# A change to a kernel

A Trainium2 kernel in raw Bass. Each change is traced through the code before it is run; then its result is given, and at the end why.

## The inputs

From the reference program:

~~~python
D_MODEL = 1024
BATCH = 1
SEQ = 256
DEPTH = 1
DEC_BATCH = 8
DEC_SEQ = 8
PAST_LEN = 2048
PAGE_SIZE = 128
N_MEM = 256
D_A = D_MODEL // 2
CONV_A = 3
D_B = D_MODEL // 2
CONV_B = 31
N_XHEADS = 4
XHEAD_DIM = D_MODEL // 8
D_X = N_XHEADS * XHEAD_DIM
N_BRANCH = 3
D_IN = 3 * D_A + 2 * D_B + D_X + N_BRANCH * D_MODEL
N_EXPERTS = 32
TOP_K = 4
D_FF = D_MODEL
SWIGLU_LIMIT = 7.0
SWIGLU_ALPHA = 1.702
MOE_BLOCK = 128
EPS = 1e-5
kernel_name = 'hybrid_gatedconv_conformer_memxattn_moe_step'
_drawn_inputs = setup_inputs
def setup_inputs(seed: int = 0) -> dict:
    key = jax.random.key(seed)
    ks = jax.random.split(key, 40)
    D = D_MODEL
    L = DEPTH
    def nrm(k, shape, scale):
        return scale * jax.random.normal(k, shape, jnp.float32)
    return {
        'x_prompt': nrm(ks[0], (BATCH, SEQ, D), 1.0),
        'x_sample': nrm(ks[1], (DEC_BATCH, DEC_SEQ, D), 1.0),
        'mem_prompt': nrm(ks[2], (BATCH, N_MEM, D), 1.0),
        'state_conv_a': nrm(ks[3], (L, DEC_BATCH, CONV_A - 1, D_A), 1.0),
        'state_conv_b': nrm(ks[4], (L, DEC_BATCH, CONV_B - 1, D_B), 0.5),
        'cache_mem_k': nrm(ks[5], (L, DEC_BATCH, N_MEM, N_XHEADS, XHEAD_DIM), 1.0),
        'cache_mem_v': nrm(ks[6], (L, DEC_BATCH, N_MEM, N_XHEADS, XHEAD_DIM), 1.0),
        'norm_mix': 1.0 + nrm(ks[7], (L, D), 0.02),
        'w_in': nrm(ks[8], (L, D, D_IN), D ** -0.5),
        'w_conv_a': nrm(ks[9], (L, CONV_A, D_A), CONV_A ** -0.5),
        'w_out_a': nrm(ks[10], (L, D_A, D), D_A ** -0.5),
        'w_conv_b': nrm(ks[11], (L, CONV_B, D_B), CONV_B ** -0.5),
        'b_conv_b': nrm(ks[12], (L, D_B), 0.02),
        'ln_conv_b_g': 1.0 + nrm(ks[13], (L, D_B), 0.02),
        'ln_conv_b_b': nrm(ks[14], (L, D_B), 0.02),
        'w_out_b': nrm(ks[15], (L, D_B, D), D_B ** -0.5),
        'norm_mem': 1.0 + nrm(ks[16], (L, D), 0.02),
        'w_mem_kv': nrm(ks[17], (L, D, 2 * D_X), D ** -0.5),
        'w_out_x': nrm(ks[18], (L, D_X, D), D_X ** -0.5),
        'w_o': nrm(ks[19], (L, D, D), D ** -0.5),
        'norm_ffn': 1.0 + nrm(ks[20], (L, D), 0.02),
        'w_router': nrm(ks[21], (L, D, N_EXPERTS), D ** -0.5),
        'b_router': nrm(ks[22], (L, N_EXPERTS), 0.01),
        'w_gu': nrm(ks[23], (L, N_EXPERTS, D, 2 * D_FF), D ** -0.5),
        'b_gu': nrm(ks[24], (L, N_EXPERTS, 2 * D_FF), 0.01),
        'w_dn': nrm(ks[25], (L, N_EXPERTS, D_FF, D), D_FF ** -0.5),
        'b_dn': nrm(ks[26], (L, N_EXPERTS, D), 0.01),
        'norm_final': 1.0 + nrm(ks[27], (D,), 0.02),
    }
def setup_inputs(seed=0):
    import zlib
    import numpy as np
    out = dict(_drawn_inputs(seed))
    spreads = {}
    factors = {'ln_conv_b_b': 2.735,
     'norm_mem': 2.854,
     'b_router': 3.011,
     'b_gu': 8.0,
     'b_dn': 8.0,
     'norm_final': 9.64,
     'ln_conv_b_g': 2.717}
    for name, (base, spread) in spreads.items():
        noise = np.random.default_rng([zlib.crc32(name.encode()), seed]).standard_normal(out[name].shape)
        drawn = base * np.exp(spread * noise) if base else spread * noise
        out[name] = __import__('jax').numpy.asarray(drawn.astype(out[name].dtype))
    for name, factor in factors.items():
        out[name] = (out[name] * factor).astype(out[name].dtype)
    return out
~~~

## The kernel

This version passes the check below. Parts that the changes do not touch are left out, as marked.

~~~python
import concourse.bass as bass
from concourse import mybir
from contextlib import ExitStack
F32 = mybir.dt.float32
I32 = mybir.dt.int32
U32 = mybir.dt.uint32
ALU = mybir.AluOpType
ACT = mybir.ActivationFunctionType
AX = mybir.AxisListType
P = 128
D = 1024
KT = D // P
SEQ = 256
NS, LS = 8, 8
T = SEQ + NS * LS
TT = 3
ROWS = [P, P, T - 2 * P]
# ... lines 18 to 22 left out
NE, TOPK = 32, 4
# ... lines 24 to 26 left out
WIN, BLK = 128, 64
# ... lines 28 to 30 left out
Q = 4
# ... lines 32 to 39 left out
ZCOL = {"b": 0, "c": 512, "h": 1024, "val": 1536, "gate": 2048, "q": 2560,
# ... lines 41 to 46 left out
AT = {ec: m for m, ec in enumerate(STREAM)}
# ... lines 48 to 52 left out
PLACES = [(NMIX + i) % SLOTS for i in range(4)] + [SLOTS, SLOTS + 1] + [(NMIX + i) % SLOTS for i in (4, 5)]
BONUS = AT[(0, 3)]
# ... lines 55 to 61 stand in the diff
    return next((j for j in range(i - 1, -1, -1) if PLACE[j] == PLACE[i]), None)
def consumed(m):
# ... lines 64 to 69 left out
def moe_arrived(m, v):
    s = moe_slot(m)
    mixer = -(-(NMIX - s) // SLOTS) if s < SLOTS else 0
    turns = PLACE.count(s)
# ... lines 74 to 77 left out
def program(nc, a, o, ctx):
    def sb(name, shape, dt=F32):
        return ctx.enter_context(nc.sbuf_tensor(name, shape, dt))
    def sem(name):
        return ctx.enter_context(nc.semaphore(name))
    ring = sb("ring", [P, SLOTS, 4096])
    XX = sb("XX", [P, 2 * TT, D])
    X, XN = XX[:, 0:TT, :], XX[:, TT:2 * TT, :]
    arena = sb("arena", [P, 19872])
    PS = ctx.enter_context(nc.psum_tensor("PS", [P, 8, 512], F32))
    def view(at, *dims):
        n = 1
        for d in dims:
            n *= d
        v = arena[:, at:at + n]
        names = "abcdef"[:len(dims)]
        if len(dims) > 1:
            v = v.rearrange(f"p ({' '.join(names)}) -> p {' '.join(names)}",
                            **{names[i]: dims[i] for i in range(1, len(dims))})
        return v
# ... lines 98 to 122 left out
    xnf = XN[:, :, :].rearrange("p a b -> p (a b)")
# ... lines 124 to 128 left out
    xT = view(8192, KT, WIN)
    L = view(9216, TT, NE)
    top = view(9312, TT, 8)
# ... lines 132 to 144 stand in the diff
    maxi = view(9858, 2).bitcast(I32)
# ... lines 146 to 153 stand in the diff
    slots = view(14816, TT, TOPK, P)
# ... lines 155 to 175 stand in the diff
    ones = sb("ones", [P, P])
# ... lines 177 to 183 stand in the diff
    slotpos = sb("slotpos", [P, 2])
    CW = sb("CW", [P, CT, CA + CB + 3])
    nmem = sb("nmem", [P, KT])
# ... lines 187 to 190 left out
    ss = sb("ss", [P, 8])
# ... lines 192 to 205 left out
        sem(s) for s in ("nmix_in", "mem_in", "small_in", "state_in"))
# ... lines 207 to 221 left out
        sem(s) for s in ("mean_done", "centred", "squared", "var_done", "ln_std", "ln_scaled", "branchB"))
    sc_done, mx_ready, exp_done, p_ready = sem("sc_done"), sem("mx_ready"), sem("exp_done"), sem("p_ready")
    pt_done, pt_read, o_done, o_read = sem("pt_done"), sem("pt_read"), sem("o_done"), sem("o_read")
    o_rows_read, o_turned = sem("o_rows_read"), sem("o_turned")
    keys_turned = sem("keys_turned")
    y_done, gated, merged_ready, wo_done, x2_ready = (
        sem(s) for s in ("y_done", "gated", "merged_ready", "wo_done", "x2_ready"))
    ffn_sq, ffn_normed, ht_done, ht_read, logits_done = (
        sem(s) for s in ("ffn_sq", "ffn_normed", "ht_done", "ht_read", "logits_done"))
    top_ready, exp4, masks_ready, pos_done, cnt_done, cnt_ready, hot_ready = (
        sem(s) for s in ("top_ready", "exp4", "masks_ready", "pos_done", "cnt_done", "cnt_ready", "hot_ready"))
    first_done, wr_ready = sem("first_done"), sem("wr_ready")
    nffn_in, bias_in, h_out = (sem(s) for s in ("nffn_in", "bias_in", "h_out"))
    bdn_in, dense_ready, rg_done, rg_ready, bd_done, bd_added = (
# ... lines 236 to 255 stand in the diff
    x_s = a["x_sample"].rearrange("s l d -> (s l) d")
    def slot(n, k):
# ... lines 258 to 260 left out
    def moe_ring(m, k):
        return room(moe_slot(m)).rearrange("p (k n) -> p k n", k=k)
# ... lines 263 to 274 left out
    def _(sp):
# ... lines 276 to 278 left out
        def mixer_chunk(n):
# ... lines 280 to 282 left out
            if n == 0:
                half = w_in[:, :, ZCOL[name]:ZCOL[name] + 256]
                sp.dma_start(slot(n, KT)[:, :, 0:256], half).then_inc(first_half, 16)
                half = w_in[:, :, ZCOL[name] + 256:ZCOL[name] + 512]
# ... lines 287 to 328 left out
                sp.dma_start(o["new_a_prompt"][0, 0], outS[NEWQ:NEW, :]).then_inc(outs, 16)
        def expert_chunk(m):
# ... lines 331 to 337 stand in the diff
        def bonus_part(i):
            return sp.dma_start(spare[i], wgu[0, :, 6 + i, :])
# ... lines 340 to 375 left out
        for tt in range(2):
# ... lines 377 to 379 left out
        sp.dma_start(o["y_sample"].rearrange("s l d -> (s l) d"), final[0:ROWS[2], 2, :]).then_inc(outs, 16)
        sp.wait_ge(outs, 16 * (9 + NS))
    @block.gpsimd
    def _(pool):
# ... lines 384 to 389 left out
        nc.gpsimd.affine_select(out=ident[:], in_=ident[:], compare_op=ALU.not_equal, fill=1.0, base=0,
                                pattern=[[-1, P]], channel_multiplier=1).then_inc(consts, 1)
# ... lines 392 to 398 stand in the diff
                       channel_multiplier=0, allow_small_or_imprecise_dtypes=True).then_inc(consts, 1)
        nc.gpsimd.memset(extA[:, :, 0:PADA], 0.0)
        nc.gpsimd.memset(extB[:, :, 0:PADB], 0.0).then_inc(consts, 1)
        for lo, hi in ((0, 16), (16, CB)):
            pool.dma_start(rowsW[lo:hi, :], a["w_conv_b"][0, lo:hi]).then_inc(small_in, 16)
# ... lines 404 to 438 left out
        def window(v):
            pool.wait_ge(main["tg_ready"], v + 1)
            for e in range(0 if v else 2, NE):
                gather(v, e)
# ... lines 443 to 460 left out
    def _(act):
        act.dma_start(nmix[:], a["norm_mix"][0].rearrange("(p k) -> p k", p=P)).then_inc(nmix_in, 16)
        chain = [0]
        def link(ins):
            chain[0] += 1
            ins.then_inc(act_chain, 1)
            act.wait_ge(act_chain, chain[0])
        act.wait_ge(consts, 1)
        nc.scalar.activation(ss[:, 7:8], eps[:], ACT.Sqrt)
        for tt in range(TT):
# ... lines 471 to 475 left out
        for tt in range(TT):
# ... lines 477 to 536 left out
        SC = float(HD) ** -0.5
# ... lines 538 to 542 left out
        def exps(i, units, psum, dst):
            for u in range(units):
                last = nc.scalar.activation(dst[:, u, :], psum[:, u * MEM:(u + 1) * MEM], ACT.Exp,
                                            bias=mx[:, i, u:u + 1], scale=SC, accum_out=sm[:, i, u:u + 1])
# ... lines 547 to 607 left out
        act.wait_ge(merged_ready, 16)
# ... lines 609 to 622 stand in the diff
            r = ROWS[tt]
            for half in range(2) if tt == 2 else (1,):
# ... lines 625 to 670 stand in the diff
        nc.scalar.activation(xT[:, 4:8, :].rearrange("p k t -> p (k t)"), PS[:, 1, :], ACT.Copy).then_inc(main["xT_ready"], 1)
        for tt in range(TT):
            r = ROWS[tt]
            act.wait_ge(top_ready, tt + 1)
            nc.scalar.activation(EX[0:r, tt, :], L[0:r, tt, :], ACT.Exp, bias=ss[0:r, 4 + tt:5 + tt]).then_inc(exp4, 1)
        act.wait_ge(h_out, 48)
        act.wait_ge(main["xt_turned"], 1)
        for h in range(2):
# ... lines 679 to 690 stand in the diff
        for tt in range(TT):
            r = ROWS[tt]
            act.wait_ge(bd_added, tt + 1)
            link(nc.scalar.activation(gbuf[0:r].rearrange("p a b -> p (a b)"), X[0:r, tt, :], ACT.Square,
                                      accum_out=ss[0:r, tt:tt + 1]))
            nc.scalar.activation(ss[0:r, tt:tt + 1], ss[0:r, tt:tt + 1], ACT.Sqrt, bias=eps[0:r, :],
                                 scale=1.0 / D).then_inc(ffn_sq, 1)
    @block.vector
    def _(dve):
# ... lines 700 to 704 left out
        def link(ins):
            dve.wait_ge(dve_chain, tick(ins))
# ... lines 707 to 752 left out
        def conv(width, ext, zs, out, w0, pad, ct, bias_col, done):
            prev = None
            out_s = out[:, ct, SEQ:T].rearrange("p (s l) -> p s l", s=NS)
            for t in range(width):
                wt = CW[:, ct, w0 + t:w0 + t + 1]
                for dst, src in ((out[:, ct, 0:SEQ], ext[:, ct, t:t + SEQ]), (out_s, zs[:, :, t:t + LS])):
                    if t >= 1:
                        dve.wait_ge(dve_chain, chain[0] - 1)
                    if t == 0:
                        if bias_col is None:
                            ins = nc.vector.tensor_scalar(dst, src, wt, None, ALU.mult)
# ... lines 764 to 793 left out
        SC = float(HD) ** -0.5
# ... lines 795 to 877 left out
        def norm(tt):
            r = ROWS[tt]
            nc.vector.scalar_tensor_tensor(XN[0:r, tt, :], X[0:r, tt, :], rstd[0:r, tt:tt + 1], nffnB[0:r, :],
                                           ALU.mult, ALU.mult).then_inc(ffn_normed, 1)
        def turned(tt):
            r = ROWS[tt]
            dve.wait_ge(ht_done, 2 * tt + 1)
            nc.vector.tensor_copy(h2T[:, tt % 2, 0:4, 0:r], turn_half(tt, 0)).then_inc(ht_read, 1)
# ... lines 886 to 905 left out
        def counts():
# ... lines 907 to 955 left out
        for tt in range(TT):
            listing(tt)
        table_list(0)
        for tt in range(TT):
            r = ROWS[tt]
            dve.wait_ge(exp4, tt + 1)
            link(nc.vector.tensor_tensor(EX[0:r, tt, :], EX[0:r, tt, :], M[0:r, tt, :], ALU.mult))
            link(nc.vector.tensor_reduce(gden[0:r, tt:tt + 1], EX[0:r, tt, :], AX.X, ALU.add))
            link(nc.vector.reciprocal(gden[0:r, tt:tt + 1], gden[0:r, tt:tt + 1]))
# ... lines 965 to 976 stand in the diff
                return PS[:, 2 * tt + half, :] if tt < 2 else PS[64 * half:64 * half + r, 7, :]
            return PS[:, 6 - 2 * tt + half, :] if tt < 2 else PS[64 * half:64 * half + r, 6, :]
        def add_sums(tt, last):
            r = ROWS[tt]
            if tt < 2:
                x = X[:, tt, :].rearrange("p (a b) -> p a b", a=2)
                bank = (2 * tt) if last else 6 - 2 * tt
                return nc.vector.tensor_tensor(x, PS[:, bank:bank + 2, :], x, ALU.add)
            for h in range(2):
# ... lines 986 to 1028 stand in the diff
                nc.vector.tensor_scalar(gbuf[:], gbuf[:], LIMIT, None, ALU.min).then_inc(main["g_ready"], 1)
                dve.wait_ge(main["gu_read"], n)
                nc.vector.tensor_scalar(ubuf[:], ubuf[:], LIMIT, -LIMIT, ALU.min, ALU.max) \
                    .then_inc(main["u_clipped"], 1)
                dve.wait_ge(main["g_ready"], n)
                dve.wait_ge(main["u_clipped"], n)
                nc.vector.scalar_tensor_tensor(ubuf[:], ubuf[:], 1.0, gbuf[:], ALU.add, ALU.mult) \
# ... lines 1036 to 1055 stand in the diff
        def last_norm(tt):
            r = ROWS[tt]
            dve.wait_ge(ffn_sq, 7 + tt + 1)
            link(nc.vector.reciprocal(rstd[0:r, tt:tt + 1], ss[0:r, tt:tt + 1]))
            nc.vector.scalar_tensor_tensor(final[0:r, tt, :], X[0:r, tt, :], rstd[0:r, tt:tt + 1], normfin[0:r, :],
# ... lines 1061 to 1067 stand in the diff
            for tt in range(TT):
# ... lines 1069 to 1080 stand in the diff
        add_products(1)
        dve.wait_ge(fin_in, 16)
# ... lines 1083 to 1087 left out
    def _(pe):
        mm = nc.tensor.matmul
        def tr(out, in_):
            n = in_.shape[0]
            return nc.tensor.transpose(out, in_, ident[0:n, 0:n])
        pe.wait_ge(consts, 3)
        for tt in range(TT):
# ... lines 1095 to 1364 left out
        def place(tt):
# ... lines 1366 to 1372 left out
        def positions(tt):
            r = ROWS[tt]
            pe.wait_ge(masks_ready, tt + 1)
            mm(place(tt), before[0:r, 0:r], M[0:r, tt, :], start=False, stop=True).then_inc(pos_done, 1)
# ... lines 1377 to 1385 stand in the diff
            for tt in tiles:
                r = ROWS[tt]
# ... lines 1388 to 1403 left out
            last.then_inc(main["moved"], 1)
        def turn_places():
# ... lines 1406 to 1420 stand in the diff
        out_proj(1, range(4))
# ... lines 1422 to 1427 left out
        turn_rows(1)
# ... lines 1429 to 1436 stand in the diff
        positions_ahead(2)
        first_tokens(1, 0)
        positions(2)
        count(range(TT)).then_inc(cnt_done, 1)
        first_tokens(1, 1)
        first_tokens(2, 0).then_inc(first_done, 1)
        first_tokens(2, 1).then_inc(main["xt_turned"], 1)
# ... lines 1444 to 1459 left out
        def slots_used(v, e):
            if v == 0:
                return pe.value_load(cnti[0:1, e:e + 1], min_val=0, max_val=T)
        def gate_up(v, e, count, between):
            n = NE * v + e
            def products(c, b):
# ... lines 1466 to 1481 stand in the diff
                products(3, 1)
            for c in range(4):
                await_chunk(v, AT[(e, c)])
                if v == 0 and c == 2 and e < 2:
                    pe.wait_ge(main["xT_ready"], e + 1)
                if c < 2:
                    second_block(v, count, lambda: products(c, 1))
                    products(c, 0).then_inc(main["chunk_used"], 1)
                elif c == 2:
                    products(2, 0)
                else:
# ... lines 1493 to 1507 stand in the diff
            if n:
                pe.wait_ge(main["zs_ready"], n)
# ... lines 1510 to 1516 stand in the diff
            def both():
                products(0, 1)
                products(1, 1)
            await_chunk(v, AT[(e, 4)])
            products(0, 0)
            await_chunk(v, AT[(e, 5)])
            second_block(v, count, both)
            products(1, 0).then_inc(main["dn_done"], 1)
        def token_sum(tt, half, last):
            r = ROWS[tt]
            if last:
                return PS[:, 2 * tt + half, :] if tt < 2 else PS[64 * half:64 * half + r, 7, :]
            return PS[:, 6 - 2 * tt + half, :] if tt < 2 else PS[64 * half:64 * half + r, 6, :]
        def bias_sum(tt):
            pe.wait_ge(bdn_in, 32)
# ... lines 1532 to 1558 stand in the diff
        def await_chunk(v, m):
            if m == BONUS:
# ... lines 1561 to 1571 stand in the diff
                    pe.wait_ge(main["xT_half"], 1)
                else:
                    pe.wait_ge(main["xT_ready"], n + 1)
                def between(c):
                    if n == 0 and c == 0:
# ... lines 1577 to 1639 stand in the diff
        "norm_mem", "w_mem_kv", "w_out_x", "w_o", "norm_ffn", "w_router", "b_router", "w_gu", "b_gu", "w_dn", "b_dn",
        "norm_final"]
_OUTS = [("y_prompt", (1, SEQ, D)), ("y_sample", (NS, LS, D)), ("new_a_prompt", (1, 1, PADA, CH)),
         ("new_b_prompt", (1, 1, PADB, CH)), ("new_k", (1, 1, MEM, HEADS, HD)), ("new_v", (1, 1, MEM, HEADS, HD)),
         ("new_a_sample", (1, NS, PADA, CH)), ("new_b_sample", (1, NS, PADB, CH))]
def kernel(**inputs):
# ... lines 1646 to 1650 left out
    arrays, ins, outs = {}, {}, {}
    for name in _INS:
        x = _np.ascontiguousarray(inputs[name])
        arrays[f"in_{name}"] = x
        ins[name] = nc.dram_tensor(f"in_{name}", x.shape, _mybir.dt.from_np(x.dtype), kind="ExternalInput").ap()
    for name, shape in _OUTS:
        outs[name] = nc.dram_tensor(f"out_{name}", shape, _mybir.dt.float32, kind="ExternalOutput").ap()
# ... lines 1658 to 1660 left out
~~~

## The check

Each version is built for the chip and then run in the instruction-level simulator with its race detector on. The run must end, and the outputs must be finite and agree with the reference within bounds. A version can fail by a data race, a semaphore race, a deadlock, NaN or inf, wrong values, a read of memory that it has not written, or a refusal by the build. The simulator fills memory that was never written with NaN and refuses most reads of bytes that still belong to an earlier tile.

## Change 1, to the kernel above

~~~diff
--- before.py
+++ after.py
@@ -55,7 +55,8 @@
 RINGED = [m for m in range(NCH) if m != BONUS]
 TURN = {m: i for i, m in enumerate(RINGED)}
 PLACE = [PLACES[i % RING] for i in range(len(RINGED))]
-GROUPS = NE - 1
+PAIRS = NE // 2
+LATE = NE - 2
 def moe_slot(m):
     return PLACE[TURN[m]]
 def before_it(i):
@@ -132,13 +133,16 @@
     idxf = view(9336, TT, 8)
     idxu = view(9360, TT, 8).bitcast(U32)
     M = view(9384, TT, NE)
-    R = view(9480, TT, NE)
-    EX = view(9576, TT, NE)
+    R_AT, EX_AT = 9480, 9576
+    R = view(R_AT, TT, NE)
+    EX = view(EX_AT, TT, NE)
     R8 = view(9672, TT, 8)
     R8i = view(9696, TT, 8).bitcast(I32)
     lowi = view(9720, TT, 8).bitcast(I32)
     slotf = view(9744, TT, 8)
     slotw = view(9768, TT, 8)
+    pairf = view(9888, PAIRS)
+    pairi = view(9904, PAIRS).bitcast(I32)
     cntf = view(9792, NE)
     cnti = view(9824, NE).bitcast(I32)
     maxf = view(9856, 2)
@@ -146,8 +150,8 @@
     gden = view(9872, TT)
     hits = view(9984, TOPK, NE)
     listed = view(10112, NE)
-    gbuf = view(10208, 2, 512)
-    ubuf = view(11232, 2, 512)
+    gbuf = view(10208, 4, 256)
+    ubuf = view(11232, 4, 256)
     TG = [view(12256 + Q * NE * i, Q, NE).bitcast(I32) for i in range(2)]
     TG1 = view(12512, 1).bitcast(I32)
     h2T = view(12768, 2, KT, P)
@@ -155,21 +159,21 @@
     hot = view(17120, 2, P)
     spare = [view(10208, 2 * D), view(12768, 2 * D)]
     entries = view(16352, TT, TOPK, NE)
-    junk2 = view(8192, D)
+    grouped = [view(8192, KT, P), view(17376, KT, P)]
     RG = xnf[:, 640:640 + 2 * T].rearrange("p (g t) -> p g t", g=2)
     GT = RG[:, 1, :]
-    GD, POS = view(16352, TT, Q, NE), view(16736, TT, Q, NE)
+    GD, POS = (xnf[:, at:at + TT * Q * NE].rearrange("p (t i e) -> p t i e", t=TT, i=Q) for at in (0, 2560))
     bdn = XN[:, 1, 512:D]
     picks = view(19424, TT, TOPK, NE)
-    sbuf = view(12768, 2, 512)
-    actT = view(13792, 2, 4, P)
+    sbuf = view(12768, 4, 256)
+    actT = view(13792, KT, P)
     XG = [view(15328, D), view(18400, D)]
-    Zs = view(16352, 2, 512)
-    bias = view(17376, 2, 512)
-    spread = XN[:, 2, :].rearrange("p (g n) -> p g n", g=2)
+    Zs = view(16352, 2, D)
+    bias = sb("bias", [P, 2, 256])
+    spread = XN[:, 2, 0:512].rearrange("p (g n) -> p g n", g=2)
     nffnB = view(18400, D)
-    RGs = sb("RGs", [P, 2, T])
-    W = [sb("W", [P, 2, T])[:], xnf[:, 0:2 * T].rearrange("p (b t) -> p b t", b=2)]
+    RGs = xnf[:, 0:2 * T].rearrange("p (g t) -> p g t", g=2)
+    W = sb("W", [P, 2, T])
     normfin = XG[0]
     final = X
     ident = sb("ident", [P, P])
@@ -177,7 +181,8 @@
     onesC = sb("onesC", [P, P])
     before = sb("before", [P, P])
     iota_e = sb("iota_e", [P, NE])
-    iota_r = sb("iota_r", [P, NE])
+    iota_rr = sb("iota_r", [P, NE + 1])
+    iota_r = iota_rr[:, 0:NE]
     iota_s = sb("iota_s", [P, WIN])
     worth = sb("worth", [P, TT])
     skip = sb("skip", [P, 1])
@@ -236,20 +241,21 @@
         sem(s) for s in ("bdn_in", "dense_ready", "rg_done", "rg_ready", "bd_done", "bd_added"))
     fin_in, fin_out = sem("fin_in"), sem("fin_out")
     tg1_ready = sem("tg1_ready")
+    regrouped, first_used, pairs_ready = sem("regrouped"), sem("first_used"), sem("pairs_ready")
     names = ("chunk_used", "spread_ready", "g_added", "u_clipped", "gathered0", "gathered1", "xt_turned", "xT_half", "xT_ready", "gu_done", "g_ready", "gu_read", "sig_done",
-             "prod", "act_ready", "ta_done", "actT_ready", "dn_done", "zs_ready", "rows_spread", "w_ready", "tok_done", "tok_added",
+             "prod", "act_ready", "actT_ready", "dn_done", "zs_ready", "zs_crossed", "rows_spread", "w_ready", "tok_done", "tok_added",
              "shifted", "listed", "table_done", "tg_ready", "list_ready", "moved")
     main = {s: sem(s) for s in names}
     bonus_in = sem("bonus_in")
     first_half = sem("first_half")
     h_rows = nc.dram_tensor("h_rows", (T, D), F32, kind="Internal").ap()
     h_quarters = h_rows.rearrange("t (i c) -> (t i) c", i=Q)
-    b_gu = a["b_gu"][0].rearrange("e (g h n) -> e g h n", g=2, h=2)
+    b_gu = a["b_gu"][0].rearrange("e (g q n) -> e g q n", g=2, q=4)
     w_in = a["w_in"][0].rearrange("(p k) n -> p k n", p=P)
     w_kv = a["w_mem_kv"][0].rearrange("(p k) n -> p k n", p=P)
     w_o = a["w_o"][0].rearrange("(t p) n -> p t n", p=P)
     wgu = a["w_gu"][0].rearrange("e (p k) n -> e p k n", p=P)
-    wdn = a["w_dn"][0].rearrange("e (h p j) n -> e h p j n", h=2, p=P)
+    wdn = a["w_dn"][0].rearrange("e (p j) n -> e p j n", p=P)
     ck = a["cache_mem_k"][0].rearrange("s (b m) h (i d) -> i m s h b d", m=32, i=4)
     cv = a["cache_mem_v"][0].rearrange("s (m p) h d -> p s m (h d)", p=P)
     x_p = a["x_prompt"][0].rearrange("(t p) d -> p t d", p=P)
@@ -331,7 +337,7 @@
             e, c = STREAM[m]
             if c < 4:
                 return sp.dma_start(moe_ring(m, 2), wgu[e, :, 2 * c:2 * c + 2, :])
-            return sp.dma_start(moe_ring(m, 4), wdn[e, c - 4])
+            return sp.dma_start(moe_ring(m, 4), wdn[e, :, 4 * (c - 4):4 * (c - 3), :])
         def free(v, m):
             name, per_window, count = consumed(m)
             sp.wait_ge(main[name], per_window * v + count)
@@ -392,7 +398,7 @@
         nc.gpsimd.affine_select(out=before[:], in_=before[:], compare_op=ALU.is_gt, fill=0.0, base=0,
                                 pattern=[[1, P]], channel_multiplier=-1)
         nc.gpsimd.iota(iota_e[:], [[1, NE]], base=0, channel_multiplier=0, allow_small_or_imprecise_dtypes=True)
-        nc.gpsimd.iota(iota_r[:], [[512, NE]], base=1024, channel_multiplier=0, allow_small_or_imprecise_dtypes=True)
+        nc.gpsimd.iota(iota_rr[:], [[512, NE + 1]], base=1024, channel_multiplier=0, allow_small_or_imprecise_dtypes=True)
         nc.gpsimd.iota(worth[:], [[P, TT]], base=-SKIP, channel_multiplier=1,
                        allow_small_or_imprecise_dtypes=True)
         nc.gpsimd.iota(iota_s[:].rearrange("p (s g f) -> p s g f", s=Q, f=4), [[32, Q], [1, 8], [8, 4]], base=0,
@@ -609,14 +615,14 @@
         act.wait_ge(y_done, 24)
         act.dma_start(nffnB[:], a["norm_ffn"].partition_broadcast(P)).then_inc(nffn_in, 16)
         for q in range(4):
-            act.dma_start(bias[32 * q:32 * q + 32], b_gu[:, :, q // 2, :]).then_inc(bias_in, 16)
+            act.dma_start(bias[32 * q:32 * q + 32], b_gu[:, :, q, :]).then_inc(bias_in, 16)
         def keep_rows(tt):
             rows = h_rows[tt * P:tt * P + ROWS[tt], :]
             act.dma_start(rows, XN[0:ROWS[tt], tt, :]).then_inc(h_out, 16)
         def norm(tt):
             r = ROWS[tt]
             act.wait_ge(x2_ready, tt + 1)
-            link(nc.scalar.activation(junk2[0:r, :], X[0:r, tt, :], ACT.Square, accum_out=ss[0:r, tt:tt + 1]))
+            link(nc.scalar.activation(XN[0:r, tt, :], X[0:r, tt, :], ACT.Square, accum_out=ss[0:r, tt:tt + 1]))
             nc.scalar.activation(ss[0:r, tt:tt + 1], ss[0:r, tt:tt + 1], ACT.Sqrt, bias=eps[0:r, :],
                                  scale=1.0 / D).then_inc(ffn_sq, 1)
         def turned(tt):
@@ -625,46 +631,49 @@
                 act.wait_ge(ht_done, 2 * tt + half + 1)
                 nc.scalar.activation(h2T[:, tt % 2, 4 * half:4 * half + 4, 0:r], turn_half(tt, half), ACT.Copy) \
                     .then_inc(ht_read, 1)
-        norm(0)
-        turned(0)
-        act.wait_ge(ffn_normed, 1)
-        keep_rows(0)
-        norm(1)
-        turned(1)
-        act.wait_ge(ffn_normed, 2)
-        keep_rows(1)
-        norm(2)
-        turned(2)
-        act.wait_ge(ffn_normed, 3)
-        keep_rows(2)
+        def regroup(tt):
+            r = ROWS[tt]
+            act.wait_ge(ffn_normed, tt + 1)
+            if tt == 2:
+                act.wait_ge(first_used, 1)
+            nc.scalar.activation(grouped[tt % 2][0:r], XN[0:r, tt, :].rearrange("p (q k) -> p k q", k=KT), ACT.Copy) \
+                .then_inc(regrouped, 1)
+            keep_rows(tt)
+        for tt in range(TT):
+            norm(tt)
+            turned(tt)
+            regroup(tt)
         def move_second():
             act.wait_ge(main["xt_turned"], 2)
             nc.scalar.activation(xT[:, 0:4, :].rearrange("p k t -> p (k t)"), PS[:, 6, :], ACT.Copy).then_inc(main["xT_half"], 1)
             nc.scalar.activation(xT[:, 4:8, :].rearrange("p k t -> p (k t)"), PS[:, 7, :], ACT.Copy).then_inc(main["xT_ready"], 1)
         def keep_places():
             act.wait_ge(rg_done, 1)
-            nc.scalar.activation(RG[:, 0, :], PS[:, 4, 0:T], ACT.Copy)
-            nc.scalar.activation(RG[:, 1, :], PS[:, 5, P:P + T], ACT.Copy)
-            nc.scalar.activation(slotpos[:], PS[:, 5, P + T:P + T + 2], ACT.Copy).then_inc(rg_ready, 1)
+            nc.scalar.activation(RG[:, 0, :], PS[:, 6, 0:T], ACT.Copy)
+            nc.scalar.activation(RG[:, 1, :], PS[:, 7, P:P + T], ACT.Copy)
+            nc.scalar.activation(slotpos[:], PS[:, 7, P + T:P + T + 2], ACT.Copy).then_inc(rg_ready, 1)
         def move_out(v, e):
             n = NE * v + e
+            own, other = slice(BLK * (e % 2), BLK * (e % 2) + BLK), slice(BLK * (1 - e % 2), BLK * (2 - e % 2))
             act.wait_ge(main["dn_done"], n + 1)
-            if n:
-                act.wait_ge(main["tok_done"], TT * (GROUPS * v + min(e, NE - 2)))
-            nc.scalar.activation(Zs[:], PS[:, 4:6, :], ACT.Copy).then_inc(main["zs_ready"], 1)
-        def window(v):
-            for e in range(NE):
+            if n > 1 and e % 2 == 0:
+                act.wait_ge(main["tok_done"], TT * (n // 2))
+            straight = nc.scalar.activation(Zs[own, :, 512 * (e % 2):512 * (e % 2) + 512], PS[own, 4:6, :], ACT.Copy)
+            if e < NE - 1:
+                straight = nc.scalar.activation(Zs[own, :, 512 * (1 - e % 2):512 * (2 - e % 2)], PS[other, 4:6, :], ACT.Copy)
+            straight.then_inc(main["zs_ready"], 1)
+        def window(v, lo, hi):
+            for e in range(lo, hi):
                 if v == 0 and e == 0:
+                    move_second()
+                if v == 0 and e == 2:
                     keep_places()
-                    move_second()
                 act.wait_ge(main["g_ready"], NE * v + e + 1)
                 nc.scalar.activation(sbuf[:], gbuf[:], ACT.Sigmoid, scale=ALPHA).then_inc(main["sig_done"], 1)
                 if e >= 1:
                     move_out(v, e - 1)
-                act.wait_ge(main["ta_done"], NE * v + e + 1)
-                nc.scalar.activation(actT[:].rearrange("p b j t -> p b (j t)"), PS[:, 6:8, :], ACT.Copy) \
-                    .then_inc(main["actT_ready"], 1)
-            move_out(v, NE - 1)
+            if hi == NE:
+                move_out(v, NE - 1)
         act.wait_ge(first_done, 1)
         nc.scalar.activation(xT[:, 0:4, :].rearrange("p k t -> p (k t)"), PS[:, 0, :], ACT.Copy).then_inc(first_moved, 1)
         act.wait_ge(main["xt_turned"], 1)
@@ -679,12 +688,18 @@
             act.dma_start(bdn[NE * h:NE * (h + 1), :], a["b_dn"][0][:, 512 * h:512 * (h + 1)]).then_inc(bdn_in, 16)
         act.wait_ge(cnt_ready, 1)
         most = act.value_load(maxi[0:1, 0:1], min_val=0, max_val=T)
-        window(0)
+        def over_window(w):
+            window(w, 0, NE)
+        window(0, 0, LATE)
         with act.If(most > WIN):
-            window(1)
+            window(0, LATE, NE)
+            over_window(1)
             with act.If(most > 2 * WIN):
-                window(2)
+                over_window(2)
                 act.nop()
+            act.nop()
+        with act.Else():
+            window(0, LATE, NE)
             act.nop()
         act.nop()
         link(nc.scalar.activation(ss[:, 7:8], eps[:], ACT.Sqrt))
@@ -965,12 +980,15 @@
             if tt == 0:
                 dve.wait_ge(h_out, 48)
                 dve.wait_ge(main["xt_turned"], 1)
-            nc.vector.tensor_scalar(GD[0:r, tt], EX[0:r, tt, None, :].to_broadcast([r, Q, NE]), gden[0:r, tt:tt + 1],
-                                    None, ALU.mult)
-            last = nc.vector.tensor_tensor(POS[0:r, tt], R[0:r, tt, None, :].to_broadcast([r, Q, NE]),
-                                           iota_r[0:r, None, :].to_broadcast([r, Q, NE]), ALU.subtract)
+            for i in range(2):
+                ex, place = (view(at + NE * tt + i, NE)[0:r, None, :].to_broadcast([r, 2, NE]) for at in (EX_AT, R_AT))
+                nc.vector.tensor_scalar(GD[0:r, tt, 2 * i:2 * i + 2], ex, gden[0:r, tt:tt + 1], None, ALU.mult)
+                last = nc.vector.tensor_tensor(POS[0:r, tt, 2 * i:2 * i + 2], place,
+                                               iota_rr[0:r, None, i:i + NE].to_broadcast([r, 2, NE]), ALU.subtract)
         last.then_inc(dense_ready, 1)
         fetch_list(0)
+        link(nc.vector.tensor_reduce(pairf, cntf[:].rearrange("p (a b) -> p a b", b=2), AX.X, ALU.max))
+        nc.vector.tensor_copy(pairi, pairf).then_inc(pairs_ready, 1)
         def token_sum(tt, half, last):
             r = ROWS[tt]
             if last:
@@ -986,43 +1004,60 @@
                 x = X[0:r, tt, h * 512:(h + 1) * 512]
                 ins = nc.vector.tensor_tensor(x, token_sum(tt, h, last), x, ALU.add)
             return ins
-        def add_tokens(v, g, tt):
-            i = GROUPS * v + g
+        def add_tokens(v, p, tt):
+            i = PAIRS * v + p
             dve.wait_ge(main["tok_done"], TT * i + tt + 1)
             if i:
                 dve.wait_ge(main["tok_added"], TT * (i - 1) + tt + 1)
-            add_sums(tt, g == NE - 2).then_inc(main["tok_added"], 1)
-        def gate_weights(v, e):
-            n = NE * v + e + 1
+            add_sums(tt, p == PAIRS - 1).then_inc(main["tok_added"], 1)
+        def gate_weights(v, p):
+            n = PAIRS * v + p + 1
             if n == 1:
                 dve.wait_ge(rg_ready, 1)
             else:
                 dve.wait_ge(main["w_ready"], n - 1)
-            nc.vector.stream_shuffle(RGs[:], RG, mask=[e] * 32).then_inc(main["rows_spread"], 1)
+                dve.wait_ge(main["tok_done"], TT * (n - 1))
+            nc.vector.stream_shuffle(RGs, RG, mask=[2 * p] * 32).then_inc(main["rows_spread"], 1)
             dve.wait_ge(main["rows_spread"], n)
             for b in range(2):
-                last = nc.vector.scalar_tensor_tensor(W[e % 2][:, b, :], RGs[:, 0, :], slotpos[:, b:b + 1], RGs[:, 1, :],
+                last = nc.vector.scalar_tensor_tensor(W[:, b, :], RGs[:, 0, :], slotpos[:, b:b + 1], RGs[:, 1, :],
                                                       ALU.is_equal, ALU.mult)
             last.then_inc(main["w_ready"], 1)
         def turn_tokens(v, e):
             dve.wait_ge(main[f"gathered{e % 2}"], 16 * Q * ((NE // 2) * v + e // 2) + 16 * (e % 2))
-            nc.vector.transpose(xT[:].rearrange("p k (s l) -> p s k l", s=Q), XG[e % 2].rearrange("p (s q k) -> p s k q", s=Q, k=KT)).then_inc(main["xT_ready"], 1)
+            rows = XG[e % 2].rearrange("p (s q k) -> p s k q", s=Q, k=KT)
+            nc.vector.transpose(xT[:].rearrange("p k (s l) -> p s k l", s=Q), rows).then_inc(main["xT_ready"], 1)
+        def turn_act(v, e):
+            n = NE * v + e + 1
+            dve.wait_ge(main["act_ready"], n)
+            if n > 1:
+                dve.wait_ge(main["dn_done"], n - 1)
+            for b in range(2):
+                rows = gbuf[:, b:4:2, :].rearrange("p i (q j) -> p i j q", j=KT)
+                last = nc.vector.transpose(actT[:, :, BLK * b:BLK * (b + 1)].rearrange("p j (i l) -> p i j l", i=2), rows)
+            last.then_inc(main["actT_ready"], 1)
         def spread_bias(v, e):
             nc.vector.stream_shuffle(spread, bias[:], mask=[e] * 32).then_inc(main["spread_ready"], 1)
-        def window(v):
-            if v:
-                turn_tokens(v, 0)
-            spread_bias(v, 0)
-            for e in range(NE):
+        def cross_last(v):
+            dve.wait_ge(main["dn_done"], NE * (v + 1))
+            nc.vector.tensor_copy(Zs[BLK:P, :, 0:512], PS[0:BLK, 4:6, :]).then_inc(main["zs_crossed"], 1)
+        def window(v, lo, hi):
+            if lo == 0:
+                if v:
+                    turn_tokens(v, 0)
+                spread_bias(v, 0)
+            for e in range(lo, hi):
                 n = NE * v + e + 1
-                if e >= 2:
+                if e >= 3 and e % 2:
                     for tt in range(TT):
-                        add_tokens(v, e - 2, tt)
+                        add_tokens(v, (e - 3) // 2, tt)
                 dve.wait_ge(main["spread_ready"], n)
                 dve.wait_ge(main["gu_done"], n)
-                g_bias, u_bias = (spread[:, i:i + 1, :].to_broadcast([P, 2, 512]) for i in range(2))
-                nc.vector.tensor_tensor(gbuf[:], PS[:, 0:2, :], g_bias, ALU.add).then_inc(main["g_added"], 1)
-                nc.vector.tensor_tensor(ubuf[:], PS[:, 2:4, :], u_bias, ALU.add).then_inc(main["gu_read"], 1)
+                if n > 1:
+                    dve.wait_ge(main["actT_ready"], n - 1)
+                g_bias, u_bias = (spread[:, i:i + 1, :].to_broadcast([P, 4, 256]) for i in range(2))
+                nc.vector.tensor_tensor(gbuf[:], PS[:, 0:4, 0:256], g_bias, ALU.add).then_inc(main["g_added"], 1)
+                nc.vector.tensor_tensor(ubuf[:], PS[:, 0:4, 256:512], u_bias, ALU.add).then_inc(main["gu_read"], 1)
                 if e + 1 < NE and n > 1:
                     turn_tokens(v, e + 1)
                 dve.wait_ge(main["g_added"], n)
@@ -1036,20 +1071,21 @@
                     .then_inc(main["prod"], 1)
                 dve.wait_ge(main["prod"], n)
                 dve.wait_ge(main["sig_done"], n)
-                grouped = [t[:].rearrange("p b (q j) -> p b j q", j=4) for t in (ubuf, sbuf)]
-                nc.vector.tensor_tensor(gbuf[:].rearrange("p b (j q) -> p b j q", j=4), *grouped, ALU.mult) \
-                    .then_inc(main["act_ready"], 1)
+                nc.vector.tensor_tensor(gbuf[:], ubuf[:], sbuf[:], ALU.mult).then_inc(main["act_ready"], 1)
                 if e + 1 < NE:
                     spread_bias(v, e + 1)
-                if e:
-                    gate_weights(v, e - 1)
-            gate_weights(v, NE - 1)
-            dve.wait_ge(main["tok_added"], TT * (GROUPS * v + NE - 2))
+                if e == 2:
+                    gate_weights(v, 0)
+                elif e >= 3 and e % 2:
+                    gate_weights(v, e // 2)
+                turn_act(v, e)
+            if hi == NE:
+                cross_last(v)
+                dve.wait_ge(main["tok_added"], TT * (PAIRS * v + PAIRS - 1))
         dve.wait_ge(h_out, 48)
         dve.wait_ge(bias_in, 64)
         dve.wait_ge(cnt_ready, 1)
         most = dve.value_load(maxi[0:1, 0:1], min_val=0, max_val=T)
-        window(0)
         def add_products(tt):
             dve.wait_ge(bd_done, tt + 1)
             add_sums(tt, True).then_inc(bd_added, 1)
@@ -1061,7 +1097,7 @@
                                            ALU.mult, ALU.mult).then_inc(fin_out, 1)
         def over_window(w):
             for tt in range(TT):
-                add_tokens(w - 1, NE - 2, tt)
+                add_tokens(w - 1, PAIRS - 1, tt)
             nc.vector.tensor_scalar(slotpos[:], slotpos[:], float(WIN), None, ALU.add)
             nc.vector.tensor_scalar(slotw[:], slotf[:], -float(WIN * w), None, ALU.add).then_inc(main["shifted"], 1)
             dve.wait_ge(main["shifted"], w)
@@ -1069,12 +1105,17 @@
                 list_slots(tt, slotw)
             table_list(w)
             fetch_list(w)
-            window(w)
+            window(w, 0, NE)
+        window(0, 0, LATE)
         with dve.If(most > WIN):
+            window(0, LATE, NE)
             over_window(1)
             with dve.If(most > 2 * WIN):
                 over_window(2)
                 dve.nop()
+            dve.nop()
+        with dve.Else():
+            window(0, LATE, NE)
             dve.nop()
         dve.nop()
         add_products(0)
@@ -1377,9 +1418,9 @@
         def first_tokens(tt, half):
             r = ROWS[tt]
             pe.wait_ge(hot_ready, tt + 1)
-            pe.wait_ge(ffn_normed, tt + 1)
+            pe.wait_ge(regrouped, tt + 1)
             for k in range(4 * half, 4 * half + 4):
-                last = mm(PS[:, half, (k % 4) * P:(k % 4 + 1) * P], XN[0:r, tt, k:D:KT], hot[0:r, tt % 2, :],
+                last = mm(PS[:, half, (k % 4) * P:(k % 4 + 1) * P], grouped[tt % 2][0:r, k, :], hot[0:r, tt % 2, :],
                           start=tt == 0 and k % 4 == 0, stop=tt == TT - 1 and k % 4 == 3)
             return last
         def count(tiles):
@@ -1406,15 +1447,15 @@
             pe.wait_ge(dense_ready, 1)
             for tt in range(TT):
                 r = ROWS[tt]
-                mm(PS[:, 4, tt * P:tt * P + r], POS[0:r, tt].rearrange("p i e -> p (i e)"), ident[0:r, 0:r],
+                mm(PS[:, 6, tt * P:tt * P + r], POS[0:r, tt].rearrange("p i e -> p (i e)"), ident[0:r, 0:r],
                    start=True, stop=True)
             for tt in range(TT):
                 r = ROWS[tt]
-                mm(PS[:, 5, P + tt * P:P + tt * P + r], GD[0:r, tt].rearrange("p i e -> p (i e)"), ident[0:r, 0:r],
+                mm(PS[:, 7, P + tt * P:P + tt * P + r], GD[0:r, tt].rearrange("p i e -> p (i e)"), ident[0:r, 0:r],
                    start=True, stop=True)
             for b in range(2):
                 for h in range(2):
-                    last = mm(PS[BLK * h:BLK * (h + 1), 5, P + T + b:P + T + b + 1], iota_s[0:1, BLK * b:BLK * (b + 1)],
+                    last = mm(PS[BLK * h:BLK * (h + 1), 7, P + T + b:P + T + b + 1], iota_s[0:1, BLK * b:BLK * (b + 1)],
                               ones[0:1, 0:1], start=True, stop=True)
             last.then_inc(rg_done, 1)
         out_proj(0, range(KT)).then_inc(wo_done, 1)
@@ -1429,8 +1470,8 @@
         out_proj(2, range(4, KT)).then_inc(wo_done, 1)
         logits(1)
         turn_rows(2)
-        for half in range(2):
-            first_tokens(0, half)
+        first_tokens(0, 0)
+        first_tokens(0, 1).then_inc(first_used, 1)
         positions_ahead(1)
         positions(1)
         logits(2)
@@ -1466,16 +1507,17 @@
                 m = AT[(e, c)]
                 if n == 0 and c == 0 and b == 1:
                     pe.wait_ge(main["xT_ready"], 1)
-                turns = [(kk, g) for kk in range(2) for g in range(2)] if c else [(kk, g) for g in range(2) for kk in range(2)]
-                for kk, g in turns:
+                for kk in range(2):
                     k = 2 * c + kk
-                    if c == 0 and kk == 0 and n:
-                        pe.wait_ge(main["gu_read" if g else "g_added"], n)
-                    for h in range(2):
-                        last = mm(PS[64 * h:64 * h + 64, 2 * g + b, :], xT[:, k, BLK * b:BLK * (b + 1)],
-                                  (spare[kk] if m == BONUS else moe_ring(m, 2)[:, kk])
-                                  [:, g * D + h * 512:g * D + (h + 1) * 512],
-                                  start=k == 0, stop=k == KT - 1)
+                    if k == 0 and n:
+                        pe.wait_ge(main["g_added"], n)
+                        pe.wait_ge(main["gu_read"], n)
+                    w = (spare[kk] if m == BONUS else moe_ring(m, 2)[:, kk]).rearrange("p (g q n) -> p g q n", g=2, q=4)
+                    for i in range(2):
+                        at = BLK * b + 32 * i
+                        for q in range(4):
+                            last = mm(PS[32 * q:32 * q + 32, 2 * i + b, :].rearrange("p (g n) -> p g n", g=2),
+                                      xT[:, k, at:at + 32], w[:, :, q, :], start=k == 0, stop=k == KT - 1)
                 return last
             def later_half():
                 products(2, 1)
@@ -1493,15 +1535,6 @@
                     second_block(v, count, later_half)
                     products(3, 0).then_inc(main["gu_done"], 1)
                 between(c)
-        def turn_act(v, e):
-            n = NE * v + e
-            pe.wait_ge(main["act_ready"], n + 1)
-            if n > 2:
-                pe.wait_ge(main["tok_added"], TT * (GROUPS * v + max(e - 2, 0)))
-            for b in range(2):
-                for j in range(4):
-                    last = tr(PS[:, 6 + b, j * P:(j + 1) * P], gbuf[:, b, j * P:(j + 1) * P])
-            last.then_inc(main["ta_done"], 1)
         def down(v, e, count):
             n = NE * v + e
             pe.wait_ge(main["actT_ready"], n + 1)
@@ -1510,7 +1543,7 @@
             def products(c, b):
                 for j in range(4):
                     for h in range(2):
-                        last = mm(PS[64 * h:64 * h + 64, 4 + b, :], actT[:, b, j, c * BLK:(c + 1) * BLK],
+                        last = mm(PS[64 * h:64 * h + 64, 4 + b, :], actT[:, 4 * c + j, b * BLK:(b + 1) * BLK],
                                   moe_ring(AT[(e, 4 + c)], 4)[:, j, h * 512:(h + 1) * 512], start=c == 0 and j == 0,
                                   stop=c == 1 and j == 3)
                 return last
@@ -1532,27 +1565,24 @@
             for half in range(2):
                 rows = slice(NE * half, NE * (half + 1))
                 mm(token_sum(tt, half, False), GT[rows, tt * P:tt * P + ROWS[tt]], bdn[rows, :], start=True, stop=False)
-        def block_sum(e, tt, b, start, stop, last):
+        def block_sum(tt, b, start, stop, last):
             for h in range(2):
-                ins = mm(token_sum(tt, h, last), W[e % 2][64 * h:64 * h + 64, b, tt * P:tt * P + ROWS[tt]],
-                         Zs[64 * h:64 * h + 64, b, :], start=start, stop=stop)
+                ins = mm(token_sum(tt, h, last), W[:, b, tt * P:tt * P + ROWS[tt]], Zs[:, b, 512 * h:512 * (h + 1)],
+                         start=start, stop=stop)
             return ins
-        def to_tokens(v, e, count, tiles, fresh, last, done):
+        def to_tokens(v, p, tiles, fresh, last, done):
             def both_blocks():
                 for tt in tiles:
-                    block_sum(e, tt, 1, fresh, False, last)
-                    ins = block_sum(e, tt, 0, False, done is not None, last)
-                    if done is not None:
-                        ins.then_inc(done, 1)
+                    block_sum(tt, 1, fresh, False, last)
+                    block_sum(tt, 0, False, True, last).then_inc(done, 1)
             def one_block():
                 for tt in tiles:
-                    ins = block_sum(e, tt, 0, fresh, done is not None, last)
-                    if done is not None:
-                        ins.then_inc(done, 1)
+                    block_sum(tt, 0, fresh, True, last).then_inc(done, 1)
             if v:
                 both_blocks()
                 return
-            with pe.If(count > BLK):
+            most_of_pair = pe.value_load(pairi[0:1, p:p + 1], min_val=0, max_val=T)
+            with pe.If(most_of_pair > BLK):
                 both_blocks()
             with pe.Else():
                 one_block()
@@ -1561,11 +1591,11 @@
                 pe.wait_ge(bonus_in, 32 * (v + 1))
             else:
                 pe.wait_ge(moe_loaded(m), moe_arrived(m, v))
-        def window(v):
-            counts = {}
-            for e in range(NE):
+        def window(v, lo, hi):
+            count = slots_used(v, lo - 1) if lo else None
+            for e in range(lo, hi):
                 n = NE * v + e
-                counts[e] = slots_used(v, e)
+                previous, count = count, slots_used(v, e)
                 if n == 0:
                     pe.wait_ge(first_moved, 1)
                 elif n == 1:
@@ -1577,63 +1607,66 @@
                         first_list()
                     if n == 0 and c == 2:
                         move_list(0)
-                    if e and c == (1 if n == 1 else 0):
-                        turn_act(v, e - 1)
-                    if e >= 2 and c in (1, 2):
+                    if n == 2 and c == 1:
+                        turn_places()
+                    if e >= 3 and e % 2 and c in (1, 2):
+                        p = (e - 3) // 2
+                        i = PAIRS * v + p
                         tiles = range(2) if c == 1 else (2,)
                         if c == 1:
-                            pe.wait_ge(main["actT_ready"], n)
                             pe.wait_ge(main["zs_ready"], n - 1)
-                            pe.wait_ge(main["w_ready"], n - 1)
+                            pe.wait_ge(main["w_ready"], i + 1)
+                            if i == 0:
+                                pe.wait_ge(pairs_ready, 1)
                         else:
-                            pe.wait_ge(main["tok_added"], TT * (GROUPS * v + e - 2) + 1)
-                        if n == 2:
+                            pe.wait_ge(main["tok_added"], TT * i + 1)
+                        if i == 0:
                             for tt in tiles:
                                 bias_sum(tt)
-                        to_tokens(v, e - 2, counts[e - 2], tiles, n > 2, False, main["tok_done"])
-                gate_up(v, e, counts[e], between)
+                        to_tokens(v, p, tiles, i > 0, False, main["tok_done"])
+                gate_up(v, e, count, between)
                 if n == 0:
-                    turn_places()
                     turn_second()
-                if n == 1:
-                    pe.wait_ge(rg_ready, 1)
                 if e:
-                    if e >= 2:
-                        pe.wait_ge(main["tok_added"], TT * (GROUPS * v + e - 2) + 2)
-                    down(v, e - 1, counts[e - 1])
-                counts.pop(e - 2, None)
-            turn_act(v, NE - 1)
-            pe.wait_ge(main["gu_read"], NE * (v + 1))
-            pe.wait_ge(main["actT_ready"], NE * (v + 1))
-            pe.wait_ge(main["zs_ready"], NE * (v + 1) - 1)
-            pe.wait_ge(main["w_ready"], NE * (v + 1) - 1)
-            to_tokens(v, NE - 2, counts[NE - 2], range(TT), True, True, None)
-            down(v, NE - 1, counts[NE - 1])
-            pe.wait_ge(main["zs_ready"], NE * (v + 1))
-            pe.wait_ge(main["w_ready"], NE * (v + 1))
+                    if e >= 3 and e % 2:
+                        pe.wait_ge(main["tok_added"], TT * (PAIRS * v + (e - 3) // 2) + 2)
+                    down(v, e - 1, previous)
+            if hi == NE:
+                pe.wait_ge(main["g_added"], NE * (v + 1))
+                pe.wait_ge(main["gu_read"], NE * (v + 1))
+                down(v, NE - 1, count)
+                pe.wait_ge(main["tok_added"], TT * (PAIRS * v + PAIRS - 1))
+                pe.wait_ge(main["w_ready"], PAIRS * (v + 1))
+                pe.wait_ge(main["zs_ready"], NE * (v + 1))
+                pe.wait_ge(main["zs_crossed"], v + 1)
         def last_tokens(v, done):
-            to_tokens(v, NE - 1, slots_used(0, NE - 1), range(TT), False, True, done)
+            to_tokens(v, PAIRS - 1, range(TT), True, True, done)
         def over_window(w):
             last_tokens(w - 1, main["tok_done"])
             for tt in range(TT):
                 last = table_part(w, tt)
             last.then_inc(main["table_done"], 1)
             move_list(w)
-            window(w)
+            window(w, 0, NE)
         def first_list():
             for tt in range(TT):
                 last = table_part(0, tt)
             last.then_inc(main["table_done"], 1)
         pe.wait_ge(cnt_ready, 1)
         most = pe.value_load(maxi[0:1, 0:1], min_val=0, max_val=T)
-        window(0)
+        window(0, 0, LATE)
         with pe.If(most > WIN):
+            window(0, LATE, NE)
             over_window(1)
             with pe.If(most > 2 * WIN):
                 over_window(2)
                 pe.nop()
+            last_tokens(1, bd_done)
             pe.nop()
-        last_tokens(0, bd_done)
+        with pe.Else():
+            window(0, LATE, NE)
+            last_tokens(0, bd_done)
+            pe.nop()
         pe.nop()
 _INS = ["x_prompt", "x_sample", "mem_prompt", "state_conv_a", "state_conv_b", "cache_mem_k", "cache_mem_v",
         "norm_mix", "w_in", "w_conv_a", "w_out_a", "w_conv_b", "b_conv_b", "ln_conv_b_g", "ln_conv_b_b", "w_out_b",
~~~

### Trace

1. The diff in order, without judgement.
   - Constants: `PAIRS = 16` and `LATE = 30` replace `GROUPS`.
   - Views: `R_AT`/`EX_AT`; new `pairf`, `pairi`; `gbuf`, `ubuf`, `sbuf` as [4, 256]; `grouped` at 8192 and 17376; `GD`, `POS`, `RGs` move into `xnf`; `actT` is [KT, P]; `Zs` is [2, 1024]; `bias` is its own tensor; `W` is single; `iota_rr` has 33 columns.
   - Semaphores: `regrouped`, `first_used`, `pairs_ready`, `zs_crossed` added; `ta_done` removed.
   - DMAs: `b_gu` split in quarters, `wdn` as (p j).
   - Scalar: Square into XN, `regroup`, `keep_places` from banks 6 and 7, split `move_out`, windows in parts.
   - Vector: shifted reads for GD/POS, pair maxima, `turn_act`, `cross_last`, per-pair weights.
   - Tensor: 32-row gate/up products, per-pair token sums, `turn_places` into banks 6 and 7, both branches of the If.

2. `grouped`. `"p (q k) -> p k q"` puts column 8q+k at [k, q], the same values as the old `XN[0:r, tt, k:D:KT]`. Does `xT` (8192) overwrite `grouped[0]` too early? `xT[:, 0:4]` is 8192..8704 and waits `first_done`, set by `first_tokens(2, 0)`, which reads k 0..3, exactly those columns. `xT[:, 4:8]` waits `xt_turned`, set after k 4..7. Tile 2 rewrites `grouped[0]` after `act.wait_ge(first_used, 1)`, set after both halves of tile 0. Closed.

3. XN regions. GD is `xnf` 0..384, RG 640..1280, `bdn` 1536..2048, `spread` 2048..2560, POS 2560..2944. RGs is 0..640 and overlaps GD. GD is last read by `turn_places`; the first `gate_weights` waits `rg_ready`, which follows `rg_done`. Vector writes GD/POS after `h_out` 48 and `xt_turned` 1, so the row stores and `regroup` reads are over.

4. Gate/up. Columns at 64b+32i+l land in PS[32q+l, 2i+b, (g n)] with ff column 256q+n. One start flag per bank and quadrant: the Trainium skill (PSUM page) limits the clear to the quadrants written, so the four q products in one bank do not disturb each other. `bias[32q+e]` holds quarter q of expert e, and the shuffle spreads e within each quadrant. This matches.

5. `turn_act`. `gbuf[32q+l, 2i+b, 8qq+j]` goes to `actT[32q+qq, j, 64b+32i+l]`, ff = 8(32q+qq)+j, which is `(p j)` of `wdn`. The down product reads `actT[:, 4 * c + j, ...]` against chunk 4c..4c+3. Rewriting `actT` waits `dn_done` n-1; PE issues down(e-1) after gate_up(e) and needs `actT_ready` e. No cycle.

6. `Zs`. Even e: own rows 0..63, PS[0:64] is half 0 into columns 0..511, PS[64:128] into 512..1023. Odd e: mirrored. For e = 31 Scalar copies only half 1, and `cross_last` copies PS[0:64] to Zs[64:128, :, 0:512]. Both engines read banks 4 and 5, but in different quadrants, which the PSUM page says may happen together. PE waits `zs_ready` and `zs_crossed`. `move_out(2)` waits `tok_done` 3, produced in gate_up(3), before down(2) completes. Closed.

7. Token sums. Pair 0 is issued at e=3, c=1: `zs_ready` 2, `w_ready` 1, `pairs_ready` 1. `w_ready` 1 comes from Vector e=2 after `rg_ready`, from Scalar e=2 after `rg_done`, from PE n=2, c=1. No cycle. At e=5 bank 6 is overwritten again: `w_ready` 2 comes from `gate_weights(0, 1)` at e=3, after all three `add_tokens` of pair 0. The same `gate_weights` waits `tok_done` 3 before rewriting W. For e=31, pair 14 waits on 45; the last pair waits `g_added`/`gu_read` 32 before reusing banks 0 to 3. Pair 15 is finished in either branch.

8. Shifted reads. For i = 1 the operand is `view(EX_AT + NE*tt + 1, NE)`, so quadrants 2 and 3 hold expert e+1 at partition e; mask 2p then picks 2p and 2p+1. The values used are right. The last column is e+1 = 32. For tt = 0 the range is 9577..9608, whose final word, 9608, is `EX[:, 1, 0]`, belonging to tile 1. For tt = 1 it is 9640, `EX[:, 2, 0]`. For tt = 2 it is 9672, the first word of R8.

9. Who writes word 9608, and is it ordered? Scalar: `activation(EX[0:r, tt, :], L[0:r, tt, :], ACT.Exp, ...).then_inc(exp4, 1)` for tt = 1 raises `exp4` to 2. Vector, in trip tt = 0, has `dve.wait_ge(exp4, tt + 1)`, that is 1. The GD lines continue this same loop: line 964 is the reciprocal and the hunk resumes at 965.

10. Could another wait order it? `dve.wait_ge(h_out, 48)` concerns DMAs that Scalar issued before the exponentials. `xt_turned` 1 comes from PE, and Scalar waits for it before the exponentials rather than after. The `link` waits are Vector's own. `exp4` 2 is waited for only in the next trip. So the Vector read of `EX[0:128, 1, 0]` in `tensor_scalar(GD[...,2:4])` and the Scalar write of `EX[:, 1, :]` have no order. Trip tt = 1 repeats this with `EX[0:64, 2, 0]` and `exp4` 3. Before the change each trip read only its own tile.

11. Does it matter numerically? The extra value lands at partition 31 of quadrants 2 and 3, and masks run only to 30. In the transposing matmul each GD column feeds only its own output partition. The result would stay right, but the two accesses to the same bytes remain unordered.

12. The R side: word R_AT+32(tt+1) was written by Vector itself in the listings or before them. Tile 1 reads rows 64..127 of tile 2's first column, in R and in EX, where tile 2 has 64 rows; whether the mixer wrote those arena words is in left-out lines.

13. `pairf` 9888..9904 and `pairi` 9904..9920 clear `gden` 9872..9875 and `hits` 9984. SBUF shrinks: 2560 bytes of `RGs` go and 2048 of `bias` arrive. Users of `ta_done` in left-out lines cannot be judged; the printed ones are removed.

14. Weighing. Layouts, pair bookkeeping and semaphores close. The fault met is the one-column overrun of step 9: Vector reads the next tile's EX word while holding only `exp4` ≥ 1. The missing order is independent of values, though on a lucky timing the exponentials are already finished. A second, weaker possibility is reading unwritten rows of the half tile. The forecast is a data race on EX.

Verdict before the run: it fails with a data race (chance of passing: 30 in 100).

### Result

The version failed with a data race.

~~~text
RaceCondition: Single-core race (core 0)
READ(arena) without proper synchronization with prior op WRITE(arena) which is Activation instruction #156, but this READ is only synchronized with Activation instructions through #155.
Prior Instruction I-2981 : ACT Activation wait:S[top_ready]>=2 out=[dt.float32@arena_set+9608:[[19872, 128], [1, 32]]] in=[dt.float32@arena_set+9248:[[19872, 128], [1, 32]], dt.float32@ss_set+5:[[8, 128], [1, 1]], 1, 0] func=ActivationFunctionType.Exp  update:S[exp4]++1
Current Instruction I-4620 : DVE TensorScalarPtr out=[dt.float32@XX_set+3136:[[6144, 128], [1, 64]]] in=[dt.float32@arena_set+9577:[[19872, 128], [0, 2], [1, 32]], dt.float32@arena_set+9872:[[19872, 128], [1, 1]]] op0=AluOpType.mult reverse0=False op1=AluOpType.bypass reverse1=False apply_transpose=False is_tensor_scalar_addr=False is_scalar_tensor_tensor=False is_tensor_tensor_scan=False negate_second_output=False 
~~~

## Trying a fix

Step 9 found it: the DVE `TensorScalarPtr` at 9577, 32 words long, ends on 9608, written by Activation #156 after `top_ready` 2. DVE holds `exp4` 1, hence only #155. Each shifted read must stay inside its tile, in `EX` and `R` alike.

~~~diff
--- before.py
+++ after.py
@@ -982,8 +982,10 @@
                 dve.wait_ge(main["xt_turned"], 1)
             for i in range(2):
-                ex, place = (view(at + NE * tt + i, NE)[0:r, None, :].to_broadcast([r, 2, NE]) for at in (EX_AT, R_AT))
-                nc.vector.tensor_scalar(GD[0:r, tt, 2 * i:2 * i + 2], ex, gden[0:r, tt:tt + 1], None, ALU.mult)
-                last = nc.vector.tensor_tensor(POS[0:r, tt, 2 * i:2 * i + 2], place,
-                                               iota_rr[0:r, None, i:i + NE].to_broadcast([r, 2, NE]), ALU.subtract)
+                for lo, hi in ((0, NE - i), (NE - i, NE))[:i + 1]:
+                    n, col = hi - lo, min(lo + i, NE - 1)
+                    ex, place = (view(at + NE * tt + col, n)[0:r, None, :].to_broadcast([r, 2, n]) for at in (EX_AT, R_AT))
+                    nc.vector.tensor_scalar(GD[0:r, tt, 2 * i:2 * i + 2, lo:hi], ex, gden[0:r, tt:tt + 1], None, ALU.mult)
+                    last = nc.vector.tensor_tensor(POS[0:r, tt, 2 * i:2 * i + 2, lo:hi], place,
+                                                   iota_rr[0:r, None, col:col + n].to_broadcast([r, 2, n]), ALU.subtract)
         last.then_inc(dense_ready, 1)
         fetch_list(0)
~~~

Shifted reads now take columns 1 to 31; the spare column 31 copies expert 31 of its own tile and is never picked by the even masks. Every `GD` and `POS` word is still written, and `dense_ready` stays on the last instruction. No read of the half tile's missing rows remains. The new one-column patterns are a small risk; a later fault in the pair windows, hidden until now, is the larger one. Chance of passing: 77 in 100.

The patched version passed the check.

The pass confirms that shifted reads kept inside their tile suffice for the check; the message names only `EX`, whether the `R` reads also had to change was not tested, and the patched version was not run on a chip. The patch cures the fault for the check without adding a wait. It costs two more Vector instructions per tile and leaves the 33rd column of `iota_rr` unread. "Every `GD` and `POS` word" holds only for rows `0:r`; tile 2 has 64.

## Why change 1 failed

The rule comes from the message: a read must be synchronized with the earlier write of the same bytes, whether or not its value is used. Before the change the lines were protected by `EX[0:r, tt, None, :]`, which kept each trip inside the tile that its own `exp4` wait covers. By the code no used value on a chip is harmed: the foreign word reaches only partition 31 of quadrants 2 and 3; not run.

On a chip. Only the checker objects to this; by the code and the pages no harm to the result on a chip follows (not run).

The trace in hindsight. Steps 8 to 10 decided it. Step 10 is inexact in "before the exponentials rather than after": the printed code has Scalar wait for `xt_turned` 1 on both sides of them. The conclusion stands, since a wait by Scalar does not make Vector wait for Scalar.

Step 7 is false in "pair 14 waits on 45": its own wait on `tok_added` is 42+1 = 43, and the following `down` waits for 44; 45 is awaited later, before pair 15.

Step 12 is false in "was written by Vector itself in the listings" for `tt = 2`: 9480+96 is 9576, `EX[:, 0, 0]`, written by Scalar's exponential and then by Vector's product with M. For the other tiles it rests on left-out lines.

Step 12's second doubt, rows 64 to 127 of tile 2's first column, is not settled by the runs; the patched version no longer reads them there. Step 13 left the unseen users of `ta_done` open.

To carry over. When a view is shifted but keeps its full width inside a loop over adjacent tiles, find the words that each trip reads past its own tile and check that the waits before that read cover the writer of those words, even if the extra values are never used.
